# A change to a kernel

A Trainium2 kernel in Tile. Each change is traced through the code before it is run; then its result is given, and at the end why.

## The inputs

From the reference program:

~~~python
D_MODEL = 1024
BATCH = 1
SEQ = 256
DEPTH = 1
CONV_DIM = 1024
CONV_WIDTH = 3
DIFF_HEADS = 8
DIFF_HEAD_DIM = 64
DIFF_V_DIM = 2 * DIFF_HEAD_DIM
Q_BLOCK = 128
N_BUCKETS = 32
MAX_DISTANCE = 128
MEM_LEN = 256
CROSS_HEADS = 4
CROSS_HEAD_DIM = D_MODEL // CROSS_HEADS
PEER_HEADS = 8
N_KEYS = 128
N_EXPERTS = N_KEYS * N_KEYS
PEER_TOPK = 16
PEER_DK = 256
PEER_DK_HALF = PEER_DK // 2
PEER_CHUNK = 128
IN_SPLITS = [CONV_DIM, CONV_DIM, CONV_DIM,
             DIFF_HEADS * 2 * DIFF_HEAD_DIM,
             DIFF_HEADS * 2 * DIFF_HEAD_DIM,
             DIFF_HEADS * DIFF_V_DIM,
             D_MODEL, D_MODEL]
IN_COLS = sum(IN_SPLITS)
DEPTH_2 = 2
N_A = DEPTH_2 // 2
N_B = DEPTH_2 - N_A
HEAD_DIM = 64
MIX_WIDTH = D_MODEL
MEM_HEADS = 4
MEM_WIDTH = MEM_HEADS * HEAD_DIM
MAIN_WIDTH = MIX_WIDTH - MEM_WIDTH
POOL_WINDOWS = (2, 4, 8, 16)
POOL_GROUPS = len(POOL_WINDOWS)
POOL_GROUP_DIM = MAIN_WIDTH // POOL_GROUPS
SWA_Q_HEADS = MAIN_WIDTH // HEAD_DIM
WINDOW = 128
def setup_inputs(seed=0):
    out = dict(first_inputs(seed))
    for name, value in second_inputs(seed + 1).items():
        if name != "x":
            out[name + "_2"] = value
    return out
def setup_inputs(seed=0):
    import zlib
    import numpy as np
    out = dict(_drawn_inputs(seed))
    spreads = {}
    factors = {'lambda_q1': 5.273,
     'lambda_k2': 8.0,
     'subln_g': 6.29,
     'norm_cross_g': 8.0,
     'norm_mem_g': 8.0,
     'norm_ffn_g': 8.0,
     'w_pq': 3.941,
     'sub_keys': 3.964,
     'peer_u': 4.354,
     'peer_v': 3.938,
     'norm_mix_2': 4.254,
     'pool_scale_2': 4.228,
     'kv_norm_2': 8.0,
     'k_norm_2': 8.0,
     'q_norm_2': 23.104,
     'mem_norm_2': 8.0,
     'mem_q_norm_2': 8.0,
     'mem_k_norm_2': 8.0,
     'sinks_2': 64.0,
     'norm_mlp_2': 5.459}
    for name, (base, spread) in spreads.items():
        noise = np.random.default_rng([zlib.crc32(name.encode()), seed]).standard_normal(out[name].shape)
        drawn = base * np.exp(spread * noise) if base else spread * noise
        out[name] = __import__('jax').numpy.asarray(drawn.astype(out[name].dtype))
    for name, factor in factors.items():
        out[name] = (out[name] * factor).astype(out[name].dtype)
    return out
~~~

## The kernel

This version passes the check below. Parts that the changes do not touch are left out, as marked.

~~~python
import math
from contextlib import ExitStack
import concourse.bass as bass
import concourse.tile as tile
from concourse import mybir
from concourse._compat import with_exitstack
F32 = mybir.dt.float32
F32R = mybir.dt.float32r
F16 = mybir.dt.float16
I32 = mybir.dt.int32
U32 = mybir.dt.uint32
AF = mybir.ActivationFunctionType
OP = mybir.AluOpType
AX = mybir.AxisListType
P = 128
T = 256
KC = 8
# ... lines 18 to 23 stand in the diff
GSCALE = 2.0 ** 15
_FIELDS = (
    ("g_mix", 8), ("one", 1), ("ident", 128), ("iota", 128), ("blk", 2),
    ("g_cross", 8), ("g_mem", 8), ("g_ffn", 8), ("g_final", 8),
    ("conv", 24), ("subln", 1), ("lamv", 256), ("pool_scale", 6), ("g_kv", 8),
    ("g_mix2", 16), ("g_memn2", 16), ("g_mlp2", 16), ("kn", 1), ("qn", 1), ("mqn", 2), ("mkn", 2),
    ("sinks", 12),
)
OFF = {}
# ... lines 33 to 37 left out
def plan(main, units, new_first=False):
    n = max([len(main)] + [a + len(b) for a, b in units])
    rank = lambda f: f.rank
    out = []
    for i in range(n):
        now = sorted(((i - a, b) for a, b in units if 0 <= i - a < len(b)), key=lambda t: t[0])
# ... lines 44 to 60 left out
def tile_two_blocks(ctx: ExitStack, tc: tile.TileContext, d: dict, outT: bass.AP):
    nc = tc.nc
    ctx.enter_context(tc.manual_schedule())
    sb = ctx.enter_context(tc.tile_pool(name="sb", bufs=1))
    pp = ctx.enter_context(tc.tile_pool(name="pp", bufs=1, space=bass.MemoryType.PSUM))
# ... lines 66 to 71 stand in the diff
        return pp.tile(shape, F32, name="lin_ps", tag="lin", bufs=2)
    def acc_ps():
        return pp.tile([P, 2, 512], F32, name="acc_ps", tag="acc", bufs=2)
    def misc_ps(shape):
        return pp.tile(shape, F32, name="misc_ps", tag="misc", bufs=2)
    def tmp(n, tag="tmp", bufs=3, dt=F32):
        return sb.tile([P, n], dt, name=tag, tag=tag, bufs=bufs)
    def mul(out, a, b):
        V.tensor_tensor(out, a, b, op=OP.mult)
    def add(out, a, b):
        V.tensor_tensor(out, a, b, op=OP.add)
    def sub(out, a, b):
        V.tensor_tensor(out, a, b, op=OP.subtract)
    def stt(out, a, s, b, op0, op1):
        V.scalar_tensor_tensor(out, a, s, b, op0=op0, op1=op1)
    def acopy(out, a, scale=1.0):
        S.activation(out, a, AF.Copy, scale=scale)
# ... lines 89 to 92 left out
    def C(name, i=0, n=None):
        a, b = OFF[name]
        return small[:, a + i:(b if n is None else a + i + n)]
    ident = C("ident")
    one = C("one")
    hA = [sb.tile([P, KC, T], F32R, name=f"hA{i}") for i in range(2)]
    acc = sb.tile([P, T], F32, name="acc")
    rbc = sb.tile([P, T], F32, name="rbc")
# ... lines 101 to 103 left out
    class Arena:
        def __init__(self, t):
            self.t, self.o = t, 0
        def take(self, *shape):
# ... lines 108 to 113 left out
            return v.rearrange(f"p ({names}) -> p {names}", **{f"a{i}": s for i, s in enumerate(shape)})
# ... lines 115 to 118 left out
    def flush():
        while late:
            late.pop(0)()
    def middle(step):
        for s in step.mid:
# ... lines 124 to 130 stand in the diff
            while state[what] < min(len(lin), n):
                f(lin[state[what]])
                state[what] += 1
        def load(s):
            s.raw = sb.tile([P, 1024], F32, name="raw", tag="raw", bufs=RB)
            nc.sync.dma_start(s.raw, s.src)
        def high(s):
            s.hi = sb.tile([P, 1024], F32R, name="whi", tag="whi", bufs=WB)
            acopy(s.hi, s.raw)
        def low(s):
# ... lines 141 to 154 stand in the diff
            if s.src is None:
                s.run()
                flush()
                continue
            def ahead(n):
                upto("hi", high, n + WB)
                upto("lo", low, n + LB)
                upto("load", load, n + LB + RB)
            done += 1
            s.ahead = lambda n=0: ahead(done + n)
            s.run(s.hi, s.lo)
            if s.hold:
                upto("lo", low, done + LB)
            else:
                s.ahead()
            flush()
    def fm(w, c, act, evac, order=EARLY):
        passes = []
        for n in range(len(order) + 1):
            passes += [(k, a, 0) for a in range(2) for ks in order[n:n + 1] for k in ks]
            passes += [(k, 0, 1) for ks in order[max(n - 1, 0):n] for k in ks]
        def run(hi, lo):
            ws = [v.rearrange("p (k n) -> p k n", k=KC) for v in (hi, lo)]
            ps = lin_ps([P, T])
            for n, (k, a, b) in enumerate(passes):
                TE.matmul(ps, ws[a][:, k], act[b][:, k], start=n == 0, stop=n == 3 * KC - 1)
            middle(step)
            evac(c, ps)
        run.label = 'fm:' + evac.__qualname__.split('.<locals>.')[-1 if 'lambda' not in evac.__qualname__ else -2] + str(c)
        step = Step(run, w[c])
        return step
    def tm(w, u, act, evac):
        st = {}
        def half(h):
            def run(hi, lo):
                wh = hi.rearrange("p (k n) -> p k n", k=4)
                wl = lo.rearrange("p (k n) -> p k n", k=4)
                if h == 0:
                    st["ps"] = lin_ps([P, 2, T])
                ps = st["ps"]
                for k in range(4):
                    for tt in range(2):
                        a0 = act[0][:, 4 * h + k, tt * P:(tt + 1) * P]
                        TE.matmul(ps[:, tt], a0, wh[:, k], start=h == 0 and k == 0 and tt == 0, stop=False,
                                  skip_group_check=True)
                        TE.matmul(ps[:, tt], a0, wl[:, k], start=False, stop=False, skip_group_check=True)
                for k in range(4):
                    for tt in range(2):
                        a1 = act[1][:, 4 * h + k, tt * P:(tt + 1) * P]
                        TE.matmul(ps[:, tt], a1, wh[:, k], start=False, stop=h == 1 and k == 3, skip_group_check=True)
# ... lines 205 to 209 left out
        return out
    def split(hi, lo, src):
        acopy(hi, src)
        late.append(lambda: sub(lo, src, hi))
    def gain_split(dst, c, src, g):
# ... lines 215 to 220 stand in the diff
        mul(t, y, y)
# ... lines 222 to 227 stand in the diff
        return y
    def spread_tokens(out, col):
        for tt in range(2):
            TE.transpose(out[:, tt * P:(tt + 1) * P], col(tt), ident)
    def token_sums(key, sq):
        ps = AT["sum", key] = misc_ps([P, 2])
        for tt in range(2):
            TE.matmul(ps[:, tt:tt + 1], sq[:, tt * P:(tt + 1) * P], one, start=True, stop=True)
    def add_square(c, src):
        t = acc if c == 0 else tmp(T, "t1k", 4)
        S.activation(t, src, AF.Square)
        if c:
            late.append(lambda: add(acc, acc, t))
    def fold(sq, n=1024):
        add(sq[:, :n], sq[:, :n], sq[:, n:2 * n])
    def token_scale(key, eps=1e-6):
        ms = tmp(2, "ms", 2)
        V.tensor_scalar(ms, AT.pop(("sum", key)), 1.0 / 1024, eps, op0=OP.mult, op1=OP.add)
        y = rsqrt(ms)
        R[key] = sb.tile([P, 2], F32, name="r_" + key)
        V.tensor_copy(R[key], y)
    def token_row(key, bc):
        ps = misc_ps([P, T])
        spread_tokens(ps, lambda tt: R[key][:, tt:tt + 1].to_broadcast([P, P]))
# ... lines 252 to 254 left out
        V.tensor_scalar(q, r, s, None, op0=OP.mult)
        return q
    steps = []
    R, AT = {}, {}
    def do(f, *a):
        def run():
            if hook: hook.label = f.__name__ + str([q for q in a if isinstance(q, (int, str))])
            f(*a)
        run.label = f.__name__
        return Step(run)
    def ranked(rank, f):
        f.rank = rank
        return f
    def scale_unit(key, sq, bc=None, also=()):
        last = [do(token_scale, key)] + list(also)
        return ([([], [do(token_sums, key, sq)]), (last, [])]
                + ([([], [do(token_row, key, bc)])] if bc is not None else []))
    def dump(name, f):
        if "dbg_" + name in d:
            steps.append(do(lambda: nc.sync.dma_start(d["dbg_" + name], f())))
    a0 = Arena(part(0, F32R))
    r1 = [a0.take(KC, T) for _ in range(2)]
    r2 = [a0.take(KC, T) for _ in range(2)]
    a1 = Arena(part(1))
    kF = a1.take(KC, T)
# ... lines 280 to 282 left out
    qF = a2.take(KC, T)
# ... lines 284 to 286 left out
    upad = [a2.take(2 + T) for _ in range(2)]
# ... lines 288 to 290 left out
    ckF = a3.take(KC, T)
    m1 = ckF
    sq_m = ckF.rearrange("p c t -> p (c t)")
    cvT = a3.take(2, 1024)
    e_bufs = [a3.take(2, T) for _ in range(2)]
# ... lines 296 to 310 stand in the diff
        V.memset(upad[0][:, 0:2], 0.0)
        V.memset(upad[1][:, 0:2], 0.0)
        t = tmp(128)
        lv = C("lamv").rearrange("p (a b n) -> p a b n", a=2, b=2)
        mul(t.rearrange("p (a n) -> p a n", a=2), lv[:, :, 0], lv[:, :, 1])
        l2 = tmp(2, "lam2", 1)
        V.tensor_reduce(l2, t.rearrange("p (a n) -> p a n", a=2), axis=AX.X, op=OP.add)
        S.activation(l2, l2, AF.Exp)
# ... lines 319 to 321 left out
        R["nlam"] = nl
        sg = sb.tile([P, 1], F32, name="subg")
        V.tensor_scalar(sg, C("subln"), 1.0 - (0.8 - 0.6 * math.exp(0.0)), None, op0=OP.mult)
        R["subg"] = sg
    def mem_chunk(c):
        gain_split(r2, c, memx[:, c], C("g_mem", c, 1))
    def mem_square(n):
        S.activation(sq_m[:, 1024 * n:1024 * (n + 1)], memx[:, 4 * n:4 * n + 4], AF.Square)
    def ev_v(dst, rname):
        def f(u, ps):
            for tt in range(2):
                acopy(dst[:, tt, u * T:(u + 1) * T], ps[:, tt], scale=R[rname][:, tt:tt + 1])
        return f
    def ev_copy(dst):
        return lambda c, ps: acopy(dst[:, c], ps)
    def ev_k(dst, bc):
        return lambda c, ps: mul(dst[:, c], ps, bc())
    def ev_cc(c, ps):
        R["tcc"] = tmp(T, "t1k", 4)
        mul(R["tcc"], ps, r2bc)
    def ev_cx(c, ps):
        u = upad[c % 2]
        mul(u[:, 2:], ps, R["tcc"])
        cv = tmp(T, "t1k", 4)
        acopy(cv, u[:, 2:], scale=C("conv", 16 + c, 1))
        stt(cv, u[:, 1:1 + T], C("conv", 8 + c, 1), cv, OP.mult, OP.add)
        stt(cv, u[:, 0:T], C("conv", c, 1), cv, OP.mult, OP.add)
        R["cv"] = cv
    def ev_cb(c, ps):
        y = tmp(T)
        mul(y, ps, R["cv"])
        split(r1[0][:, c], r1[1][:, c], y)
    def ev_gc(c, ps):
        t = tmp(T)
        mul(t, ps, rbc)
        S.activation(t, t, AF.Tanh, scale=0.5)
        stt(thc[:, c], t, 1.0, rbc, OP.add, OP.mult)
    def ev_ga(c, ps):
        t = tmp(T)
        mul(t, ps, rbc)
        S.activation(tha[:, c], t, AF.Tanh, scale=0.5)
    def at_logits(h):
        ps = AT["l"] = acc_ps()
        for qb, o in ((1, 0), (0, T)):
            nk = P * (qb + 1)
            for c in range(2):
                TE.matmul(ps[:, c, o:o + nk], qF[c * 64:(c + 1) * 64, h, qb * P:(qb + 1) * P],
                          kF[c * 64:(c + 1) * 64, h, :nk], start=True, stop=True)
    def at_exps(h):
        nb, sm = tmp(4, "nb", 4), tmp(4, "sm", 4)
        for qb, o in ((1, 0), (0, T)):
            nk, s = P * (qb + 1), s_bufs[qb]
            stt(s[:, :, :nk], AT["l"][:, :, o:o + nk], R["r8"][:, qb:qb + 1],
                bias[:, h:h + 1, T - nk:].to_broadcast([P, 2, nk]), OP.mult, OP.add)
            V.tensor_reduce(nb[:, 2 * qb:2 * qb + 2], s[:, :, :nk], axis=AX.X, op=OP.max, negate=True)
            for c in range(2):
                n = 2 * qb + c
                S.activation(e_bufs[qb][:, c, :nk], s[:, c, :nk], AF.Exp, bias=nb[:, n:n + 1],
                             accum_out=sm[:, n:n + 1])
        AT["sm"] = sm
    def at_probs(h):
# ... lines 383 to 385 left out
        mul(s2_, s2_, R["nlam"].to_broadcast([P, 2]))
# ... lines 387 to 390 left out
    def at_transpose(h):
        ps = misc_ps([P, 2, T])
        for qb in range(2):
            for kb in range(qb + 1):
                TE.transpose(ps[:, kb, qb * P:(qb + 1) * P], s_bufs[qb][:, 0, kb * P:(kb + 1) * P], ident)
# ... lines 396 to 399 left out
    def at_out(h):
        aT = aT_bufs[h % 2]
        ps = AT["o"] = misc_ps([P, T])
        TE.matmul(ps, vT[:, 0, h * P:(h + 1) * P], aT[:, 0], start=True, stop=False, skip_group_check=True)
        TE.matmul(ps[:, P:], vT[:, 1, h * P:(h + 1) * P], aT[:, 1, P:], start=False, stop=True,
                  skip_group_check=True)
    def at_square(h):
        V.tensor_copy(o_at[:, h], AT["o"])
        AT["sq"] = tmp(T, "t1k", 4)
        S.activation(AT["sq"], AT["o"], AF.Square)
    def at_sums(h):
        ps = AT["ss"] = misc_ps([P, 2])
        for tt in range(2):
            TE.matmul(ps[:, tt:tt + 1], AT["sq"][:, tt * P:(tt + 1) * P], one, start=True, stop=True)
    def at_mean(h):
        V.tensor_scalar(ms_at[:, 2 * h:2 * h + 2], AT["ss"], 1.0 / 128, 1e-5, op0=OP.mult, op1=OP.add)
    def at_scale():
        AT["r"] = rsqrt(ms_at)
    def at_row(h):
        ps = AT["row"] = misc_ps([P, T])
        spread_tokens(ps, lambda tt: AT["r"][:, 2 * h + tt:2 * h + tt + 1].to_broadcast([P, P]))
    def at_norm(h):
        y = tmp(T)
        stt(y, AT["row"], R["subg"], o_at[:, h], OP.mult, OP.mult)
        split(r2[0][:, h], r2[1][:, h], y)
# ... lines 425 to 431 stand in the diff
    gates = [fm(d["w_ga"], c, hA, ev_ga) for c in range(KC)] + [fm(d["w_gc"], c, hA, ev_gc) for c in range(KC)]
# ... lines 433 to 439 stand in the diff
             (58, scale_unit("mem", sq_m))]
    for h in range(8):
        units += [(10 + 6 * h, [([], [do(at_logits, h)]), ([do(at_exps, h)], []), ([do(at_probs, h)], []),
                               ([], [do(at_transpose, h)]), ([], [do(at_out, h)]), ([do(at_square, h)], []),
                               ([], [do(at_sums, h)]), ([do(at_mean, h)], [])])]
    units += [(62, [([do(at_scale)], [])])]
    units += [(63, [([do(at_norm, h - 1)] if h else [], [do(at_row, h)] if h < KC else []) for h in range(KC + 1)])]
    def ev_convout(c, ps):
        mul(m1[:, c], ps, thc[:, c])
    def ev_attnout(c, ps):
        t = tmp(T)
# ... lines 451 to 453 left out
    def ev_mix(c, ps):
        stt(x[:, c], ps, 0.5, x[:, c], OP.mult, OP.add)
        gain_split(hA, c, x[:, c], C("g_cross", c, 1))
        add_square(c, x[:, c])
    convout = [fm(d["w_conv_out"], c, r1, ev_convout) for c in range(KC)]
    attnout = [fm(d["w_attn_out"], c, r2, ev_attnout) for c in range(KC)]
    mixout = [fm(d["w_mix_out"], c, r1, ev_mix) for c in range(KC)]
    units += [(66, [([], [do(token_row, "mem", rbc)])])]
    steps += plan(qk[0:3:2] + sv + qk[1:4:2] + qk[4:] + conv + gates + convout, units)
    dump("qF", lambda: qF)
    dump("kF", lambda: kF)
# ... lines 465 to 468 left out
    steps += attnout
    steps += plan(mixout, [(0, [([do(mem_chunk, c)], []) for c in range(KC)])])
    dump("x1", lambda: x)
    dump("x1", lambda: x)
    def cross_scales():
        R["rx16"] = scaled(R["cross"], 1.0 / 16, "r_cross16")
    def softmax_rows(ps, scales, nb_scale, e):
        nb, sm = tmp(2, "nb", 4), tmp(2, "sm", 4)
        V.tensor_reduce(nb, ps[:, :, :T], axis=AX.X, op=OP.max, negate=True)
        mul(nb, nb, nb_scale)
        for i in range(2):
            S.activation(e[:, i], ps[:, i, :T], AF.Exp, bias=nb[:, i:i + 1], scale=scales[i],
# ... lines 481 to 486 left out
    def cr_logits(h):
        ps = AT["l"] = acc_ps()
        for tt in range(2):
            for k in range(2):
                TE.matmul(ps[:, tt, :T], qF[:, 2 * h + k, tt * P:(tt + 1) * P], ckF[:, 2 * h + k],
                          start=k == 0, stop=k == 1)
    def cr_exps(h):
        AT["cr", h] = softmax_rows(AT["l"], [R["rx16"][:, tt:tt + 1] for tt in range(2)], R["rx16"], e_bufs[h % 2])
# ... lines 495 to 498 left out
    def tr_pair(e, dst):
        ps = acc_ps()[:, 0].rearrange("p (m t) -> p m t", m=2)
        for tt in range(2):
            for m in range(2):
                TE.transpose(ps[:, m, tt * P:(tt + 1) * P], e[:, tt, m * P:(m + 1) * P], ident)
        acopy(dst, ps)
    def cr_out(h):
        for j in range(2):
            ps = AT["o", j] = misc_ps([P, T])
            for m in range(2):
                TE.matmul(ps, cvT[:, m, h * T + j * P:h * T + (j + 1) * P], aT_bufs[h % 2][:, m],
# ... lines 510 to 513 left out
    cq = [fm(d["w_cq"], c, hA, ev_copy(qF)) for c in range(KC)]
    kq = [ck[2 * h:2 * h + 2] + cq[2 * h:2 * h + 2] for h in range(4)]
    main = kq[0] + kq[1] + cv_[0:2] + kq[2] + cv_[2:4] + kq[3] + cv_[4:8]
    units = [(2, scale_unit("cross", acc, also=[do(cross_scales)]))]
    for h, (a, b) in enumerate(((4, 10), (8, 16), (14, 22), (19, 23))):
        units += [(a, [([], [do(cr_logits, h)]), ([do(cr_exps, h)], []), ([do(cr_probs, h)], []),
                       ([], [do(cr_turn, h)])]), (b, [([], [do(cr_out, h)]), ([do(cr_split, h)], [])])]
    steps += plan(main, units)
    def ev_co(c, ps):
        add(x[:, c], ps, x[:, c])
        gain_split(r2, c, x[:, c], C("g_ffn", c, 1))
        add_square(c, x[:, c])
    steps += [fm(d["w_co"], c, r1, ev_co) for c in range(KC)]
# ... lines 527 to 563 left out
        ps = misc_ps([P, 2, P])
# ... lines 565 to 569 left out
    units = [(0, scale_unit("ffn", acc, rbc)), (1, [([do(peer_scales)], [])])]
# ... lines 571 to 612 left out
        V.tensor_reduce(sm, e3, axis=AX.X, op=OP.add)
# ... lines 614 to 619 left out
        V.tensor_scalar(sh_u, pu, 3, None, op0=OP.logical_shift_right)
        V.tensor_copy(t3, sh_u)
        V.tensor_scalar(sh_u, pu, 7, None, op0=OP.bitwise_and)
# ... lines 623 to 628 left out
        V.tensor_scalar(t, t3, 1.0, 8.0, op0=OP.is_equal, op1=OP.mult)
# ... lines 630 to 658 left out
        cols, ps = slice(tt * P, (tt + 1) * P), AT["tk"]
# ... lines 660 to 666 left out
        total, at, by = sum(w for w, _ in items), 0, [[] for _ in range(last - first)]
# ... lines 668 to 673 left out
    def ev_u(c, ps):
        t0, a = prog["tokens"], where(c)
# ... lines 676 to 698 left out
            GW["ps"] = acc_ps().rearrange("p a (b i) -> p (a b) i", i=P)
        (i_hot, _), gj = GW.pop(q)
# ... lines 701 to 704 left out
    def gate_store(q):
        n, t0 = prog["chunks"], 8 * (q // 2)
# ... lines 707 to 716 left out
    head, tail = u_steps[:N_FIRST], u_steps[N_FIRST:]
    n = (N_FIRST - 1) // 2
    units = topk(0, 1, n) + topk(1, n, N_FIRST - 2)
    head[0].mid.append(do(open_part, 0))
    head[2].mid = [do(open_part, 1), do(open_part, 2)] + head[2].mid
    steps += [head[0], do(pq_scores, 15)] + plan(head, units)[1:]
    units, n = [], len(tail)
    for q in range(64):
        a = (q * (n - 4)) // 64
        units += [(a, [([do(gate_hot, q)], [do(gate_low, q)]), ([], [do(gate_sum, q)])]
# ... lines 727 to 729 left out
    steps += plan(tail, units)
    dump("ij", lambda: rbc)
    dump("g16", lambda: acc)
# ... lines 733 to 735 left out
    def wa_split(c):
        w = tmp(2 * T, "two", 2, F32R)
        wa[c] = w[:, :T], w[:, T:]
        split(wa[c][0], wa[c][1], where(c))
    def v_step(c):
        def run(hi, lo):
            if c == 0:
                wa["ps"] = [acc_ps() for _ in range(2)]
            w = wa.pop(c)
            for tt in range(2):
                ts_ = slice(tt * P, (tt + 1) * P)
                for dh in range(2):
                    ps = wa["ps"][tt][:, dh]
                    ds = slice(dh * 512, (dh + 1) * 512)
                    TE.matmul(ps, w[0][:, ts_], hi[:, ds], start=c == 0, stop=False)
                    TE.matmul(ps, w[0][:, ts_], lo[:, ds], start=False, stop=False)
                    TE.matmul(ps, w[1][:, ts_], hi[:, ds], start=False, stop=c == P - 1)
# ... lines 753 to 757 left out
    B = {}
    def open_b():
        b0 = Arena(part(0, F32R))
        B["p0"] = [b0.take(KC, T) for _ in range(2)]
        B["p1"] = [b0.take(KC, T) for _ in range(2)]
        b1 = Arena(part(1))
        B["mem"] = b1.take(KC, T)
        B["me"] = [B["mem"][:, 4 * c:4 * c + 4] for c in range(2)]
        B["mk"] = [b1.take(2, T) for _ in range(2)]
        B["mv"] = [b1.take(2, T) for _ in range(2)]
# ... lines 768 to 771 left out
        mul(g[:, 0:KC], C("g_final"), C("g_mix2", 0, KC))
        stt(g[:, KC:KC + 2], C("mqn"), 0.125, C("mkn"), OP.mult, OP.mult)
        stt(g[:, KC + 2:KC + 3], C("qn"), 0.125, C("kn"), OP.mult, OP.mult)
        B["nsink"] = sb.tile([P, 12], F32, name="nsink")
        V.tensor_scalar(B["nsink"], C("sinks"), -1.0, None, op0=OP.mult)
    def open_c():
# ... lines 778 to 791 left out
        B["sqs"] = sq, b2.t[:, 0:KC * T]
        B["aT"] = [[b3.take(2, T) for _ in range(2)] for _ in range(2)]
        B["aT"] += [[B["sq"][:, 4 * n + 2 * i:4 * n + 2 * i + 2] for i in range(2)] for n in range(2)]
        nc.sync.dma_start(B["pm"], d["pool_m"])
    def mem2_chunk(c):
        S.activation(B["sqm"][:, c * T:(c + 1) * T], B["mem"][:, c], AF.Square)
        for l in range(2):
            gain_split(B["p0"] if l == 0 else B["p1"], c, B["mem"][:, c], C("g_memn2", 8 * l + c, 1))
    def head_sums(key, vals):
        n = len(vals)
        ps = AT["hs", key] = AT["free"].rearrange("p (t n) -> p t n", t=2) if key == "qc" else misc_ps([P, 2, 2 * n])
        for c in range(n):
            for tt in range(2):
                TE.matmul(ps[:, tt, 2 * c:2 * c + 2], AT["sq", key][c][:, tt * P:(tt + 1) * P], C("blk"),
                          start=True, stop=True, skip_group_check=True)
    def head_squares(key, vals):
# ... lines 808 to 814 stand in the diff
        ms = tmp(16, "hs_ms", 2)[:, :2 * n]
# ... lines 816 to 829 stand in the diff
            AT["wide"] = []
            for c in range(2):
                w = tmp(2 * P, "tmp").rearrange("p (t h n) -> p t h n", t=2, h=2)
                V.tensor_copy(w, R["h", key][:, :, first + 2 * c:first + 2 * c + 2].unsqueeze(3).to_broadcast([P, 2, 2, 64]))
                AT["wide"].append(w)
        def rows():
            ps = AT["rows"] = misc_ps([P, 2, T])
            for c in range(2):
                spread_tokens(ps[:, c], lambda tt: AT["wide"][c][:, tt].rearrange("p h n -> p (h n)"))
# ... lines 839 to 845 stand in the diff
            a = B[name]
            for i in sub_:
                a = a[i]
            acopy(a[:, c], ps)
        return f
    def ev_tokens(name, l, rkey):
        def f(u, ps):
            a = B[name] if l is None else B[name][l]
            for tt in range(2):
                acopy(a[:, tt], ps[:, tt], scale=R[rkey][:, tt:tt + 1])
        return f
    def later(name):
        return LateB(B, name)
    mk = [[fm(d[f"w_mk{l}"], c, later(f"p{l}"), ev_to("mk", l)) for c in range(2)] for l in range(2)]
    mv = [tm(d[f"w_mv{l}"], 0, later(f"p{l}"), ev_tokens("mv", l, "mem2")) for l in range(2)]
# ... lines 861 to 865 left out
    main = v_steps[:m] + mk[0] + v_steps[m:]
    folds = [([do(lambda w=w: fold(B["sqm"], w))], []) for w in (1024, 512, 256)]
    steps += plan(main, [(n + 41, folds), (n + 44, scale_unit("mem2", later("sqm"))), (m + 2, k_unit("mk0", "mem2", ("mk", 0), KC))])
# ... lines 869 to 871 left out
    def ot_turn():
        AT["ot"] = [acc_ps() for _ in range(2)]
        for c in range(KC):
            ps = AT["ot"][c // 4][:, (c % 4) // 2, (c % 2) * T:(c % 2 + 1) * T]
            for tt in range(2):
                TE.transpose(ps[:, tt * P:(tt + 1) * P], B["ot"][:, tt, c * P:(c + 1) * P], ident)
    def ot_add(n):
        add(x[:, 2 * n:2 * n + 2], AT["ot"][n // 2][:, n % 2].rearrange("p (c t) -> p c t", c=2), x[:, 2 * n:2 * n + 2])
    def ot_split(c):
        gain_split(hA, c, x[:, c], B["gains"][:, c:c + 1])
    def ot_square(n):
        S.activation(B["sqs"][0][:, 1024 * n:1024 * (n + 1)], x[:, 4 * n:4 * n + 4], AF.Square)
    def ot_square_g(c):
        S.activation(B["sqs"][1][:, c * T:(c + 1) * T], x[:, c], AF.Square, scale=C("g_final", c, 1))
    def b_fold(i, n=1024):
        fold(B["sqs"][i], n)
    def ot_sums():
        ps = AT["ots"] = misc_ps([P, 2, 2])
        for tt in range(2):
            for i in range(2):
                TE.matmul(ps[:, tt, i:i + 1], B["sqs"][i][:, tt * P:(tt + 1) * P], one, start=True, stop=True)
    def ot_scales():
        m, r = tmp(4, "ot_m", 1), tmp(2, "ot_r", 1)
# ... lines 895 to 899 left out
        y = rsqrt(m)
        for key in ("final", "mix2_0"):
            R[key] = sb.tile([P, 2], F32, name="r_" + key)
        V.tensor_copy(R["final"], y[:, 0:2])
        mul(R["mix2_0"], y[:, 0:2], y[:, 2:4])
    def final_chunk(c):
        stt(x[:, c], x[:, c], C("g_final", c, 1), acc, OP.mult, OP.mult)
    def me_logits(l, c):
        ps = AT["ml", c] = acc_ps()
        for i in range(2):
            o = i * 64
            for tt in range(2):
                TE.matmul(ps[:, i, tt * T:(tt + 1) * T], B["qm"][o:o + 64, c, tt * P:(tt + 1) * P],
                          B["mk"][l][o:o + 64, c], start=tt == 0, stop=tt == 1, skip_group_check=True)
    def me_exps(key, c):
        ps = AT["ml", c].rearrange("p i (t m) -> p (i t) m", t=2)
        r = R["h", key][:, :, 2 * c:2 * c + 2]
        nb, sm = tmp(4, "nb", 4), tmp(4, "sm", 4)
        V.tensor_reduce(nb, ps, axis=AX.X, op=OP.max, negate=True)
        mul(nb.rearrange("p (i t) -> p t i", i=2), nb.rearrange("p (i t) -> p t i", i=2), r)
        for i in range(2):
            for tt in range(2):
                n = 2 * i + tt
                S.activation(B["me"][c][:, n], ps[:, n], AF.Exp, bias=nb[:, n:n + 1], scale=r[:, tt, i:i + 1],
                             accum_out=sm[:, n:n + 1])
        AT["me", c] = sm
    def me_probs(c):
        sm, e = AT["me", c], B["me"][c]
# ... lines 928 to 930 left out
    def me_turn(c):
        ps = acc_ps()
# ... lines 933 to 939 left out
        ps = AT["mo", c] = misc_ps([P, T])
# ... lines 941 to 954 left out
    def pool_means(u):
        ps = misc_ps([P, 2, T])
        for j in range(2):
            c = 2 * u + j
            g0, g1 = GRP[c]
            for g, lo, hi in ((g0, 0, P),) if g0 == g1 else ((g0, 0, 64), (g1, 64, P)):
                f = slice(c * P + lo, c * P + hi)
                TE.matmul(ps[lo:hi, j], B["uT"][:, 0, f], B["pm"][:, g, 0:T], start=True, stop=False,
                          skip_group_check=True)
                TE.matmul(ps[lo:hi, j, P:], B["uT"][:, 1, f], B["pm"][:, g, T:], start=False, stop=True,
                          skip_group_check=True)
        acopy(B["q"][:, 2 * u:2 * u + 2], ps)
    def pool_mix(pair):
        AT["po"] = acc_ps()
        for oc in range(3):
# ... lines 970 to 972 left out
            for n, k in enumerate(kcs):
                TE.matmul(ps, B["pw"][:, first + n], B["q"][:, 3 * pair + k], start=n == 0 and oc != 1,
                          stop=n == len(kcs) - 1, skip_group_check=True)
    def pool_split(pair):
        for oc in range(3):
            c, ps = 3 * pair + oc, AT["po"][:, oc // 2, (oc % 2) * T:(oc % 2 + 1) * T]
            gain_split(B["p0"], c, ps, C("pool_scale", c, 1))
    def pool_unit(pair):
        return [([], [do(pool_mix, pair)]), ([do(pool_split, pair)], [])]
    def ev_out(c, ps):
        add(x[:, c], ps, x[:, c])
        gain_split(hA, c, x[:, c], C("g_mlp2", c, 1))
        add_square(c, x[:, c])
    def panels(w, act, last_evac):
        n, st_ = w.shape[0], {}
        def part_(k, o, hi, lo):
# ... lines 989 to 991 left out
            TE.matmul(ps, hi[:, c], h[0], start=k == 0 and o % 2 == 0, stop=False, skip_group_check=True)
            TE.matmul(ps, hi[:, c], h[1], start=False, stop=False, skip_group_check=True)
            TE.matmul(ps, lo[:, c], h[0], start=False, stop=k == n - 1, skip_group_check=True)
        def evac(o, m):
            ps = st_["ps"][o // 4][:, (o % 4) // 2].rearrange("p (c t) -> p c t", c=2)[:, o % 2:o % 2 + m]
            add(x[:, o:o + m], ps, x[:, o:o + m])
            flush()
            last_evac(o, m)
        def panel(k):
            def run(hi, lo):
                if k == 0:
                    st_["ps"] = [acc_ps() for _ in range(2)]
                if k < n - 2:
                    for o in range(KC):
                        part_(k, o, hi, lo)
                    middle(step)
                elif k == n - 2:
                    st_["w"] = hi, lo
                    for o in (0, 1, 4, 5):
                        part_(k, o, hi, lo)
                    middle(step)
                else:
                    def parts(k, *os_):
                        for o in os_:
                            part_(k, o, *((hi, lo) if k == n - 1 else st_["w"]))
# ... lines 1017 to 1027 left out
                    flush()
# ... lines 1029 to 1032 left out
    def mlp(l, last_evac, extra=()):
        hid = {}
        key = f"mlp{l}"
        def ev_up(c, ps):
            if c < LAG - 1:
                acopy(B["q"][:, c], ps)
            else:
                up_split(c, ps)
        def up_split(c, a):
            t, q = tmp(T), tmp(T)
            stt(t, a, 0.0, rbc, OP.max, OP.mult)
            h = hid[c] = [B["p1"][i][:, c % KC] for i in range(2)]
            S.activation(h[0], t, AF.Square)
            mul(q, t, t)
            late.append(lambda: sub(h[1], q, h[0]))
        def up_late(c):
            up_split(c, B["q"][:, c])
            flush()
        ups = [fm(d[f"w_up{l}"], c, hA, ev_up, order=LATE if l else EARLY) for c in range(32)]
        downs = panels(d[f"w_down{l}"], lambda k: hid[k], last_evac)
# ... lines 1053 to 1063 stand in the diff
    main = mv[0] + mk[1] + pq + um + mv[1]
    def load_b(name, key):
        nc.sync.dma_start(B[name], d[key])
    units = [(3, [([do(load_b, "pw", "pool_w")], [])]), (0, [([], [do(ot_turn)]), ([do(ot_add, n) for n in range(4)], []),
                  ([do(ot_split, c) for c in range(4)] + [do(ot_square, n) for n in range(2)], []),
                  ([do(ot_split, c) for c in range(4, 8)] + [do(ot_square_g, c) for c in range(4)], []),
# ... lines 1070 to 1072 left out
                  ([], [do(token_row, "final", acc)])]),
             (6, head_unit("mq0", "mix2_0", qm)), (7, mem_att(0, 0, "mq0")), (8, mem_att(0, 1, "mq0")),
# ... lines 1075 to 1077 left out
    steps += [do(open_c), do(ot_evac, 0), do(ot_evac, 1)] + plan(main, units)
    dump("x3", lambda: x)
    dump("mk0", lambda: B["mk"][0])
    dump("mv0", lambda: B["mv"][0])
    steps += [fm(d["w_out2_0"], c, later("p0"), ev_out, order=(OUT[:6], OUT[6:])) for c in range(KC)]
    dump("x4", lambda: x)
    dump("cat0", lambda: B["p0"][0].bitcast(F32))
# ... lines 1085 to 1091 stand in the diff
    pq = [fm(d["w_in2_1"], c, hA, lambda c, ps: acopy(B["qm"][:, c - 6], ps), order=LATE) for c in (6, 7)]
    ks = [fm(d["w_k2"], c, later("p1"), ev_to("k")) for c in range(2)]
    vs = tm(d["w_v2"], 0, later("p1"), ev_tokens("v", None, "mix2_1"))
    def kv_split(c):
        gain_split(B["p1"], c, x[:, c], C("g_kv", c, 1))
    def sw_logits(c):
        if c < 3:
            ps = acc_ps()
            AT["sl", c] = [ps[:, i] for i in range(2)]
        else:
            AT["sl", c] = [AT.pop("spare") if (c, i) == (3, 0) else misc_ps([P, 3 * P]) for i in range(2)]
        for i in range(2):
            o = i * 64
            for qb, at in ((1, 0), (0, T)):
                nk = P * (qb + 1)
                TE.matmul(AT["sl", c][i][:, at:at + nk], B["q"][o:o + 64, c, qb * P:(qb + 1) * P], B["k"][o:o + 64, c // 3, :nk],
                          start=qb == 1, stop=qb == 0, skip_group_check=True)
    def sw_exps(c, key, n):
        r = R["h", key][:, :, 2 * n:2 * n + 2]
        nb, sm, es = tmp(4, "nb", 4), tmp(4, "sm", 4), tmp(4, "es", 4)
        n2, e2 = nb.rearrange("p (b i) -> p b i", b=2), es.rearrange("p (b i) -> p b i", b=2)
        sink, nsink = (v[:, 2 * c:2 * c + 2].unsqueeze(1).to_broadcast([P, 2, 2]) for v in (C("sinks"), B["nsink"]))
        for qb, at in ((1, 0), (0, T)):
# ... lines 1115 to 1119 left out
        V.tensor_tensor(n2, n2, nsink, op=OP.min)
        add(e2, sink, n2)
        for qb, at in ((1, 0), (0, T)):
            nk, s = P * (qb + 1), B["s"][c % 4][:, :, at:at + P * (qb + 1)]
            for i in range(2):
                n = 2 * qb + i
                S.activation(s[:, i, :nk], s[:, i, :nk], AF.Exp, bias=nb[:, n:n + 1], accum_out=sm[:, n:n + 1])
        S.activation(es, es, AF.Exp)
        AT["sw", c] = sm, es
    def sw_probs(c):
        sm, es = AT["sw", c]
        add(sm, sm, es)
        V.reciprocal(sm, sm)
        for qb, at in ((1, 0), (0, T)):
            nk, s = P * (qb + 1), B["s"][c % 4][:, :, at:at + P * (qb + 1)]
            for i in range(2):
                r = sm[:, 2 * qb + i:2 * qb + i + 1]
                V.tensor_scalar(s[:, i, :nk], s[:, i, :nk], r, None, op0=OP.mult)
    def sw_turn(c):
        for i in range(2):
            ps = lin_ps([P, 2, T])
            for qb in range(2):
                for kb in range(qb + 1):
                    o = kb * P + (0 if qb else T)
                    TE.transpose(ps[:, kb, qb * P:(qb + 1) * P], B["s"][c % 4][:, i, o:o + P], ident)
            acopy(B["aT"][c % 4][i][:, 0], ps[:, 0])
            acopy(B["aT"][c % 4][i][:, 1, P:], ps[:, 1, P:])
    def sw_out(c):
        ps = AT["so", c] = lin_ps([P, T])
        for i in range(2):
            kv = QSLOT[2 * c + i] // 3
            o = ps[i * 64:(i + 1) * 64]
            TE.matmul(o, B["v"][:, 0, kv * 64:(kv + 1) * 64], B["aT"][c % 4][i][:, 0], start=True, stop=False,
                      skip_group_check=True)
            TE.matmul(o[:, P:], B["v"][:, 1, kv * 64:(kv + 1) * 64], B["aT"][c % 4][i][:, 1, P:], start=False,
                      stop=True, skip_group_check=True)
    def sw_split(c):
        split(B["p0"][0][:, c], B["p0"][1][:, c], AT["so", c])
    def swa(c, key, n):
        turn = [([do(sw_probs, c)], []), ([], [do(sw_turn, c)])] if c < 3 else [([do(sw_probs, c)], [do(sw_turn, c)])]
        return [([], [do(sw_logits, c)]), ([do(sw_exps, c, key, n)], [])] + turn + [
                ([], [do(sw_out, c)]), ([do(sw_split, c)], [])]
    def spare():
        AT["spare"] = ps = misc_ps([P, 512])
        AT["free"] = ps[:, 3 * P:3 * P + 12]
    qs = [lambda c=c: B["q"][:, c] for c in range(6)]
    def x_square(n):
# ... lines 1167 to 1173 stand in the diff
    at = ((7, "qb", 0), (9, "qb", 1), (10, "qb", 2), (12, "qc", 0), (13, "qc", 1), (14, "qc", 2))
    at = ((8, "qb", 0),) + at[1:]
    units += [(n, swa(c, *key)) for c, (n, *key) in enumerate(at)]
    def ev_out1(o, n):
        for c in range(o, o + n):
            gain_split(hA, c, x[:, c], C("g_mlp2", 8 + c, 1))
    wo = panels(d["w_out2_1"], lambda k: [B["p0"][i][:, OUT[k]] for i in range(2)], ev_out1)
    steps += plan(pq + ks + pr[:3] + vs + pr[3:] + wo, units, new_first=True)
    dump("x6", lambda: x)
    dump("cat1", lambda: B["p0"][0].bitcast(F32))
# ... lines 1184 to 1190 stand in the diff
    def __getitem__(self, i):
        return self.get()[i]
def _layout(inputs):
    import numpy as np
    def c(a):
        return np.ascontiguousarray(np.asarray(a), dtype=None)
    def fm(w):
        n = w.shape[1] // P
        return c(w.reshape(KC, P, n, P).transpose(2, 1, 0, 3).reshape(n, P, 1024))
# ... lines 1200 to 1208 left out
    for n, name in enumerate(("cb", "cc", "cx", "q", "k", "v", "gc", "ga")):
        part = w[:, n * 1024:(n + 1) * 1024]
        out["w_" + name] = tmw(part) if name == "v" else fm(part)
    for name in ("w_conv_out", "w_attn_out", "w_mix_out", "w_cq", "w_co", "w_pq"):
        out[name] = fm(i[name][0])
    out["w_ck"] = fm(i["w_ckv"][0][:, :1024])
# ... lines 1215 to 1219 left out
    for l in range(2):
# ... lines 1221 to 1223 left out
        out[f"w_in2_{l}"] = fm(win)
        out[f"w_out2_{l}"] = fm(wout) if l == 0 else c(wout.reshape(KC, P, 1024)[list(OUT)])
        out[f"w_mk{l}"] = fm(i["w_mem_kv_2"][l][:, :256])
        out[f"w_mv{l}"] = tmw(i["w_mem_kv_2"][l][:, 256:])
        out[f"w_up{l}"] = fm(i["w_up_2"][l])
        out[f"w_down{l}"] = c(i["w_down_2"][l].reshape(32, P, 1024))
    out["w_k2"] = fm(i["w_kv_2"][:, :256])
# ... lines 1231 to 1261 left out
    out["swab"] = c(sw[:, list(QSLOT)])
    s = np.zeros((P, N_SMALL), f32)
    def put(name, a):
        lo, hi = OFF[name]
        s[:, lo:hi] = a
# ... lines 1267 to 1272 left out
    for name, key in (("g_mix", "norm_mix_g"), ("g_cross", "norm_cross_g"), ("g_mem", "norm_mem_g"),
# ... lines 1274 to 1302 left out
~~~

## The check

Each version is built for the chip and then run in the instruction-level simulator with its race detector on. The run must end, and the outputs must be finite and agree with the reference within bounds. A version can fail by a data race, a semaphore race, a deadlock, NaN or inf, wrong values, a read of memory that it has not written, or a refusal by the build. The simulator fills memory that was never written with NaN and refuses most reads of bytes that still belong to an earlier tile. Tile gives a tile its slot at its first write; tiles of one tag take their slots in the order in which the code first writes them, while other ready work may be reordered; a deadlock over slots is found when the kernel is built.

## Change 1, to the kernel above

~~~diff
--- before.py
+++ after.py
@@ -18,6 +18,7 @@
 NEG = -1e30
 OUT = (6, 7, 0, 1, 2, 3, 4, 5)
 QSLOT = (0, 3, 1, 4, 2, 5, 6, 9, 7, 10, 8, 11)
+PAIRS = ((0, 1), (2, 3), (4, 5), (6, 7))
 EARLY, LATE = ((0, 1, 2, 3, 4, 5), (6, 7)), ((0, 1, 4, 5), (2, 3), (6, 7))
 PARTS = ((0, 32), (32, 56), (56, 92), (92, 128))
 N_FIRST = 64
@@ -66,6 +67,7 @@
     V, S, TE = nc.vector, nc.scalar, nc.tensor
     hook = d.get("hook")
     if hook: V, S, TE = hook.wrap(V, 'DVE'), hook.wrap(S, 'Activation'), hook.wrap(TE, 'PE')
+    WARM = 7
     WB, LB, RB = 3, 2, 3
     late = []
     def lin_ps(shape):
@@ -124,7 +126,7 @@
             s.run()
         flush()
         if hook: hook.label = step.label
-    def execute(steps, loads, opening):
+    def execute(steps, opening):
         lin = [s for s in steps if s.src is not None]
         state = {"load": 0, "hi": 0, "lo": 0}
         def upto(what, f, n):
@@ -141,14 +143,14 @@
             s.lo = sb.tile([P, 1024], F32R, name="wlo", tag="wlo", bufs=LB + 1)
             sub(s.lo, s.raw, s.hi)
         done = 0
-        for n, f in enumerate(loads):
-            f()
-            upto("load", load, min(n + 1, RB))
-        for n in range(WB):
-            opening[n]()
-            upto("hi", high, n + 1)
-            flush()
-            upto("lo", low, min(n + 1, LB))
+        warm_up()
+        known = {"load": load, "hi": high, "lo": low}
+        for f in opening:
+            if f in known:
+                upto(f, known[f], state[f] + 1)
+            else:
+                f()
+                flush()
         upto("load", load, LB + RB)
         for s in steps:
             if hook: hook.label = s.label
@@ -215,6 +217,8 @@
         acopy(dst[0][:, c], src, scale=g)
         late.append(lambda: stt(dst[1][:, c], src, g, dst[0][:, c], OP.mult, OP.subtract))
     def rsqrt(ms):
+        return rsqrt_end(ms, *rsqrt_start(ms))
+    def rsqrt_start(ms):
         n = ms.shape[1]
         y, t, u = tmp(n, "rs_y", 4), tmp(n, "rs_t", 2), tmp(n, "rs_t", 2)
         V.tensor_scalar(y.bitcast(I32), ms.bitcast(I32), -0.5, 1594954813.0, op0=OP.mult, op1=OP.add)
@@ -222,6 +226,8 @@
         mul(t, t, ms)
         stt(u, t, -2.25331261, t, OP.add, OP.mult)
         stt(y, u, 2.2825238, y, OP.add, OP.mult)
+        return y, t
+    def rsqrt_end(ms, y, t):
         stt(t, y, -0.5, y, OP.mult, OP.mult)
         mul(t, t, ms)
         stt(y, t, 1.5, y, OP.add, OP.mult)
@@ -296,15 +302,18 @@
     s_bufs = [a3.take(2, T) for _ in range(2)]
     aT_bufs = [a3.take(2, T) for _ in range(2)]
     sq_a = a3.t[:, a3.o - 2048:a3.o]
+    def warm_up():
+        V.memset(acc, 0.0)
+        for _ in range(WARM):
+            TE.matmul(lin_ps([P, T]), acc[:, :P], acc, start=True, stop=True)
     def load_x(c):
         nc.sync.dma_start(x[:, c:c + 2], d["xT"][:, c:c + 2])
-    def start_norm(n):
-        if n < 2:
-            for c in range(4 * n, 4 * n + 4):
-                gain_split(hA, c, x[:, c], C("g_mix", c, 1))
-        else:
-            for c in (0, 4):
-                S.activation(sq_a[:, c * T:(c + 4) * T], x[:, c:c + 4], AF.Square)
+    def start_norm(c):
+        for c in (c, c + 1):
+            gain_split(hA, c, x[:, c], C("g_mix", c, 1))
+    def start_squares():
+        for c in (0, 4):
+            S.activation(sq_a[:, c * T:(c + 4) * T], x[:, c:c + 4], AF.Square)
     def start_scales():
         mul(r2bc, rbc, rbc)
         R["r8"] = scaled(R["mix"], 0.125, "r8")
@@ -425,7 +434,7 @@
     sv = [s for u in range(4) for s in tm(d["w_v"], u, hA, ev_v(vT, "mix"))]
     qk = []
     for c in range(KC):
-        qk += [fm(d["w_q"], c, hA, ev_copy(qF)), fm(d["w_k"], c, hA, ev_k(kF, lambda: rbc))]
+        qk += [fm(d["w_q"], c, hA, ev_copy(qF), order=PAIRS), fm(d["w_k"], c, hA, ev_k(kF, lambda: rbc))]
     conv = []
     for c in range(KC):
         conv += [fm(d["w_cc"], c, hA, ev_cc), fm(d["w_cx"], c, hA, ev_cx), fm(d["w_cb"], c, hA, ev_cb)]
@@ -433,7 +442,7 @@
     ck = [fm(d["w_ck"], c, r2, ev_k(ckF, lambda: rbc)) for c in range(KC)]
     cv_ = [s for u in range(4) for s in tm(d["w_cv"], u, r2, ev_v(cvT, "mem"))]
     units = [(0, [([do(fold, sq_a)], []), ([do(fold, sq_a, 512), do(fold, sq_a, 256)], [])]),
-             (1, scale_unit("mix", sq_a, rbc)), (4, [([do(start_scales)], [])]),
+             (2, scale_unit("mix", sq_a, rbc)), (5, [([do(start_scales)], [])]),
              (1, [([do(nc.sync.dma_start, bias, d["relb"])], [])]), (8, [([do(nc.sync.dma_start, memx, d["memT"])], [])]),
              (54, [([do(mem_square, 0), do(mem_square, 1)], []), ([do(fold, sq_m, 1024)], []),
                    ([do(fold, sq_m, 512)], []), ([do(fold, sq_m, 256)], [])]),
@@ -808,7 +817,7 @@
         AT["sq", key] = [tmp(T, "t1k", 4) for _ in vals]
         for c, v in enumerate(vals):
             S.activation(AT["sq", key][c], v(), AF.Square)
-    def head_scales(key, rkey, n):
+    def head_means(key, rkey, n):
         rcol, a = R[rkey], AT["hs", key]
         r2 = tmp(2, "hs_r2", 2)
         stt(r2, rcol, 1.0 / 64, rcol, OP.mult, OP.mult)
@@ -816,14 +825,20 @@
         m3 = ms.rearrange("p (t n) -> p t n", t=2)
         for tt in range(2):
             V.tensor_scalar(m3[:, tt], a[:, tt], r2[:, tt:tt + 1], 1e-6, op0=OP.mult, op1=OP.add)
-        y = rsqrt(ms)
+        AT["hm", key] = ms, rsqrt_start(ms)
+    def head_scales(key, rkey, n, whole=True):
+        if whole:
+            head_means(key, rkey, n)
+        ms, (y, t) = AT.pop(("hm", key))
+        rsqrt_end(ms, y, t)
+        rcol = R[rkey]
         R["h", key] = r = sb.tile([P, 2, n], F32, name="rh_" + key)
         mul(r, y.rearrange("p (t n) -> p t n", t=2), rcol.unsqueeze(2).to_broadcast([P, 2, n]))
     def head_unit(key, rkey, vals, pause=0):
         first, sums = do(head_squares, key, vals), do(head_sums, key, vals)
         return (([([first], []), ([], [sums])] if pause else [([first], [sums])])
                 + [([do(head_scales, key, rkey, 2 * len(vals))], [])])
-    def k_unit(key, rkey, dst, gain, others=()):
+    def k_unit(key, rkey, dst, gain, others=(), slow=False):
         first = 2 * len(others)
         vals = [lambda c=c: B[dst[0]][dst[1]][:, c] if len(dst) > 1 else B[dst[0]][:, c] for c in range(2)]
         def wide():
@@ -839,7 +854,11 @@
         def fin():
             for c in range(2):
                 stt(vals[c](), vals[c](), B["gains"][:, gain:gain + 1], AT["rows"][:, c], OP.mult, OP.mult)
-        head, (scales, _) = head_unit(key, rkey, list(others) + vals)
+        n, (head, (scales, _)) = 2 * len(others) + 4, head_unit(key, rkey, list(others) + vals)
+        if slow:
+            scales = [do(head_scales, key, rkey, n, False), do(wide)]
+            return [head, ([do(head_means, key, rkey, n)], []), (scales, []), ([], []), ([], [do(rows)]),
+                    ([do(fin)], [])]
         return [head, (scales + [do(wide)], []), ([], [do(rows)]), ([do(fin)], [])]
     def ev_to(name, *sub_):
         def f(c, ps):
@@ -1053,11 +1072,11 @@
         out = ups[:LAG]
         for k in range(32):
             out += ups[k + LAG:k + LAG + 1] + downs[k:k + 1]
-        units = [(l, scale_unit(key, acc, rbc)), (LAG - 1, [([do(up_late, c)], []) for c in range(LAG - 1)])]
+        units = [(2 * l, scale_unit(key, acc, rbc))] + [(LAG - 1 + 2 * c, [([do(up_late, c)], [])]) for c in range(LAG - 1)]
         if l:
-            units += [(0, [([do(add_square, c, x[:, c]) for c in range(KC)], [])])]
+            units += [(0, [([do(add_square, c, x[:, c]) for c in range(4 * n, 4 * n + 4)], []) for n in range(2)])]
         return plan(out, units + list(extra))
-    LAG = 5
+    LAG = 6
     pq = [fm(d["w_in2_0"], c, hA, lambda c, ps: acopy(B["qm"][:, c - 6], ps)) for c in (6, 7)]
     um = [s for u in range(3) for s in tm(d["w_um"], u, hA, ev_main)]
     qm = [lambda c=c: B["qm"][:, c] for c in range(2)]
@@ -1085,7 +1104,7 @@
     def ev_down0(o, n):
         for c in range(o, o + n):
             gain_split(hA, c, x[:, c], C("g_mix2", 8 + c, 1))
-    steps += mlp(0, ev_down0, [(20, k_unit("mk1", "mem2", ("mk", 1), KC + 1)),
+    steps += mlp(0, ev_down0, [(20, k_unit("mk1", "mem2", ("mk", 1), KC + 1, slow=True)),
                                (30, [([do(load_b, "swab", "swab")], [])])])
     dump("x5", lambda: x)
     pr = [fm(d["w_in2_1"], c, hA, ev_to("q")) for c in range(6)]
@@ -1167,7 +1186,7 @@
         S.activation(B["sq"][:, 4 * n:4 * n + 4], x[:, 4 * n:4 * n + 4], AF.Square)
     units = [(0, [([do(kv_split, c) for c in range(4 * n, 4 * n + 4)], []) for n in range(2)]),
              (0, [([do(x_square, n)], []) for n in range(2)] + [([do(b_fold, 0)], []), ([do(b_fold, 0, 512), do(b_fold, 0, 256)], [])]),
-             (3, scale_unit("mix2_1", LateB(B, None, lambda: B["sqs"][0]))),
+             (4, scale_unit("mix2_1", LateB(B, None, lambda: B["sqs"][0]))),
              (4, k_unit("qa", "mix2_1", ("k",), KC + 2, qm)),
              (5, mem_att(1, 0, "qa")), (6, mem_att(1, 1, "qa")), (7, head_unit("qb", "mix2_1", qs[:3])),
              (12, [([], [do(spare)])]), (12, head_unit("qc", "mix2_1", qs[3:]))]
@@ -1184,7 +1203,10 @@
     def ev_down1(o, n):
         nc.sync.dma_start(outT[o:o + n].rearrange("c p t -> p c t"), x[:, o:o + n])
     steps += mlp(1, ev_down1)
-    execute(steps, [lambda c=c: load_x(c) for c in range(0, KC, 2)], [lambda n=n: start_norm(n) for n in range(WB)])
+    xs = [lambda c=c: load_x(c) for c in range(0, KC, 2)]
+    norms = [lambda c=c: start_norm(c) for c in range(0, KC, 2)]
+    execute(steps, [xs[0], "load", xs[1], xs[2], "load", xs[3], "load", norms[0], "hi", "lo", norms[1], norms[2], "hi",
+                    norms[3], "lo", start_squares, "hi"])
 class LateB:
     def __init__(self, B, name, get=None):
         self.get = get or (lambda: B[name])
~~~

### Trace

1. Inventory, in diff order.
   - Adds `PAIRS` (a pass order) and `WARM = 7`.
   - `execute` loses `loads`. It calls `warm_up()` and walks a list of names and functions for "load", "hi" and "lo" (tags raw, whi, wlo).
   - `rsqrt` splits into `rsqrt_start`, which returns `y, t`, and `rsqrt_end` (tags rs_y 4, rs_t 2).
   - `warm_up`: memset of `acc`, then 7 matmuls into tag lin (bufs 2). `start_norm` takes pairs; `start_squares` is separate.
   - q steps use `order=PAIRS`. The mix scale unit moves 1→2 and `start_scales` 4→5.
   - `head_means` is split from `head_scales`. `k_unit` gains `slow`, which moves `wide` and `rows` (tag tmp, bufs 3; tag misc).
   - `mlp`: the scale unit moves to `2 * l`, `up_late` is spread out, squares come in two groups, LAG 5→6.
   - `mk1` becomes `slow=True`. `scale_unit("mix2_1")` moves 3→4. The opening order is a list.

2. Is `PAIRS` a complete order? For n = 0..4 the passes give 8·2 with activation high plus 8 with activation low, 24 = 3·KC. `stop` falls at n = 23, so this closes.

3. Warm-up: are bytes read before they are written? `V.memset(acc, 0.0)` covers [P, T]; both operands are fp32 in SBUF, and the output is fp32 [P, 256], 1 KiB in one bank. Seven tiles rotate through two lin slots. Nobody reads them, each starts and stops its own group, and release follows the matmul. Later writes of `acc` come after its readers by tracked dependency. Closed by `start=True, stop=True`.

4. Opening. Loads: raw 0, 1, 2, against RB = 3. "hi" 0, "lo" 0, "hi" 1, "lo" 1, "hi" 2 follow. Each hi finds its raw loaded, and both lo follow their hi. The next `upto("load", load, LB + RB)` issues raw 3 and 4 into slots freed by lo 0 and lo 1. wlo has LB + 1 = 3 slots and whi has 3. x chunks 0..7 are loaded before the norms that read them. The first step finds hi and lo. Closed.

5. `rsqrt` split. `t` and `u` fill both rs_t slots, and `rsqrt_end` reuses `t` and `y` in place. `head_scales` ignores the return but reads `y`, which is updated in place. For mk1 the pair is held for one step; the mlp0 token scale ran at step 1, so no other rsqrt falls between. Closed by `AT.pop(("hm", key))`.

6. Mix scale at 2: sums at 2, `token_scale` at 3. Main index 3 is the second half of v unit 0, whose `ev_v` reads `R["mix"]`. This works only if vector items of a step run in `middle`, before the evacuation. The lines of `plan` that attach them are left out, but `middle` runs `step.mid`, and `fm` calls `middle(step)` before `evac(c, ps)`. The row lands at 4 and `start_scales` at 5, after it.

7. mlp with LAG = 6. Indices 0..5 are ups 0..5; then 6+2k is up k+6 and 7+2k is down k. `up_late(c)` is at 5+2c for c = 0..4, and down c at 7+2c. `hid[c]` exists two steps early. p1 slot c is rewritten by up c+8 at 10+2c, after down c. `B["q"]` chunks 0..4 are in use, within the six that `qs` names. Closed.

8. mk1 slow unit at 20: squares and sums at 20 (up 13), means at 21 (down 7), scales and `wide` at 22 (up 14), nothing at 23 (down 8), `rows` at 24 (up 15), `fin` at 25. `wide` takes two tiles `w = tmp(2 * P, "tmp")` of a tag with three slots. Who takes tag tmp before `rows` reads them? Step 22's own evacuation does: `t, q = tmp(T), tmp(T)` in `up_split`, since 14 ≥ LAG − 1. The first writes are w0, w1, t14, q14, so four tiles meet three slots. t14 cannot be released, because `mul(q, t, t)` reads it. q14 must wait for w0, whose last reader is `spread_tokens` in `rows`, on TensorE in step 24.

9. Can TensorE reach those transposes while VectorE stands at `mul(q, t, t)`? Step 23's low weights were issued at the end of step 21 (done = 22, `upto("lo", low, done + LB)` reaches count 24, indices up to 23). So down 8 can run. Step 24's low weights need count 25, issued at the end of step 22 (done = 23). That `sub(s.lo, s.raw, s.hi)` is a VectorE instruction placed after step 22's evacuation, hence behind the blocked `mul`. `middle` contains no call of `ahead`, so nothing issues it earlier. The Trainium skill's PSUM page states that the VectorE queue is strict FIFO and that matmuls start in program order.

10. Step 24's matmuls read `ws[1]`, the low weights, and all stand before `middle(step)` and so before the transposes. The cycle is: `mul(q14)` waits for w0's release; the release waits for the rows transposes; these stand behind up 15's matmuls; these wait for `sub` of lo 24; that stands behind `mul(q14)`. `manual_schedule` points to code order being kept, so no reordering escape shows.

11. Does the old layout have the same cycle? With LAG = 5, `wide` was at 21 (up 13) and `rows` at 22 (down 8). The same four tiles met three slots, but lo 22 was issued at the end of step 20, before the blocked `mul`, so TensorE passed down 8 and reached the transposes. The one-step gap was safe; the two-step gap outruns LB = 2. This agrees with the old version passing.

12. Remaining places: `mix2_1` has sums at 4 and its scale at 5, beside qa's `head_scales` at 5. `scale_unit` is listed first and both are at stage 1, so a stable sort keeps `R["mix2_1"]` first; the `new_first` handling is left out. The split squares of mlp 1 land at 0 and 1, before the sums at 2.

13. Weighing: the tag tmp cycle in mlp 0 is certain if `plan` puts vector items into `mid` at the stated index, as step 6 supports. It would be found at build as a slot deadlock. The remaining doubt is the hidden body of `plan`. The forecast is a deadlock.

Verdict before the run: it deadlocks (chance of passing: 12 in 100).

### Result

The version deadlocked.

~~~text
DeadlockException: Deadlock detected!
Tile tmp_16073 (needed by I-16076, InstTensorTensor from kernel.py::82) is waiting for a slot of tag 'tmp' (without tag= or offset=, a tile's tag is its name) of pool 'sb' (bufs=3); all of that tag's slots are held by tmp_16068, tmp_16070, tmp_16072.
Tile raw_16081 (needed by I-16082, InstDMACopy from kernel.py::138) is waiting for a slot of tag 'raw' (without tag= or offset=, a tile's tag is its name) of pool 'sb' (bufs=3); all of that tag's slots are held by raw_15947, raw_15987, raw_16036.
If the tiles on a line above must be live at the same time, raise bufs= for their tag or give some of them another tag.
  line 1320, in kernel: with tile.TileContext(nc) as tc:
~~~

## Trying a fix

Steps 8 to 10 found this cycle. tmp_16068 and tmp_16070 fit `wide`'s two tiles, tmp_16072 fits `t` and tmp_16073 `q`; I-16076 is the product `mul(q, t, t)`. `wide` must run after step 22's evacuation, so it moves into the empty stage.

~~~diff
--- before.py
+++ after.py
@@ -857,6 +857,6 @@
         n, (head, (scales, _)) = 2 * len(others) + 4, head_unit(key, rkey, list(others) + vals)
         if slow:
-            scales = [do(head_scales, key, rkey, n, False), do(wide)]
-            return [head, ([do(head_means, key, rkey, n)], []), (scales, []), ([], []), ([], [do(rows)]),
+            scales = [do(head_scales, key, rkey, n, False)]
+            return [head, ([do(head_means, key, rkey, n)], []), (scales, []), ([do(wide)], []), ([], [do(rows)]),
                     ([do(fin)], [])]
         return [head, (scales + [do(wide)], []), ([], [do(rows)]), ([do(fin)], [])]
~~~

`wide` now runs at 23, a down panel whose evacuation takes no `tmp` tile, and `rows` at 24. The low weights of step 24 are issued at the end of 22, with nothing blocked ahead of them. The stages of `rows` and `fin` stay. A second fault may have been hidden, chiefly the order of `mix2_1` and qa at index 5, which rests on left-out lines of `plan`. Chance of passing: 80 in 100.

The patched version passed the check.

The run confirms that with `wide` at 23 no slot cycle is left, and the check found no second fault at index 5; the patched version was not run on a chip. The patch cures the fault. It gives up one of the two steps between `wide` and `rows`. "`wide` must run after step 22's evacuation" is too strong: `rows` at 23 would also break the cycle by the code.

## Why change 1 failed

A tile's slot returns only after its last access, here its last reader, so where all of the tag's slots are held and no other can come free, that reader may not stand behind work that the waiting instruction holds up. The rule comes from the code (bufs=3, LB = 2, code order kept) and the message. In the passing kernel `rows` came one step after `wide`, and that step's low half had been issued before the wait.

On a chip. The build stops while the instructions are being ordered, so no program exists and nothing reaches a chip.

The trace in hindsight. Steps 8 to 10 decided it, and they hold.

Steps 6 and 9 lean on left-out parts of `plan` and `tm`, while `middle` is printed whole, its loop body in the diff; step 12 leans on the handling of `new_first`. The first result settles the placement in mlp 0 that step 13 doubted, and that no reordering escapes. The patched version passed with the `mix2_1` and qa units of step 12 unchanged, so their order did not fail the check; the left-out handling stays unseen.

To carry over. When a unit is stretched over more pipeline steps, count the tiles of a shared tag taken between producer and consumer, and check whether the consumer's step needs a prefetch issued behind the instruction that waits for a slot: here a gap of two steps with LB = 2.
